# A change to a kernel

A Trainium2 kernel in raw Bass. Each change is traced through the code before it is run; then its result is given, and at the end why.

## The inputs

From the reference program:

~~~python
D_MODEL = 1024
BATCH = 1
SEQ = 256
DEPTH = 2
ML_HEADS = 4
ML_DIM = 128
ML_WIDTH = ML_HEADS * ML_DIM
ML_CHUNK = 64
CONV_W = 4
AT_HEADS = 8
AT_KV_HEADS = 2
AT_DIM = 64
AT_WIDTH = AT_HEADS * AT_DIM
KV_WIDTH = AT_KV_HEADS * AT_DIM
IDX_HEADS = 4
IDX_DIM = 64
TOPK_MAX = 256
Q_BLOCK = 128
ROPE_THETA = 500000.0
D_FF_DENSE = 2816
N_EXPERTS = 8
TOP_K_EXPERTS = 2
D_FF_EXPERT = 3584
ALPHA = (2 * DEPTH) ** 0.25
BETA = (8 * DEPTH) ** -0.25
LN_EPS = 1e-5
N_DENSE = (DEPTH + 1) // 2
N_MOE = DEPTH // 2
PROJ_SIZES = (ML_WIDTH, ML_WIDTH, ML_WIDTH, ML_WIDTH, ML_HEADS, ML_HEADS,
              AT_WIDTH, KV_WIDTH, KV_WIDTH, IDX_HEADS * IDX_DIM, IDX_DIM, IDX_HEADS)
D_IN_PROJ = sum(PROJ_SIZES)
kernel_name = "hybrid_mlstm_dsa_moe_deepnorm"
_drawn_inputs = setup_inputs
def setup_inputs(seed: int = 0) -> dict:
    key = jax.random.key(seed)
    ks = jax.random.split(key, 24)
    def nrm(k, shape, scale):
        return jax.random.normal(k, shape, jnp.float32) * scale
    return {
        "x": nrm(ks[0], (BATCH, SEQ, D_MODEL), 1.0),
        "w_in": nrm(ks[1], (DEPTH, D_MODEL, D_IN_PROJ), D_MODEL ** -0.5),
        "ml_conv_w": nrm(ks[2], (DEPTH, CONV_W, 2 * ML_WIDTH), CONV_W ** -0.5),
        "ml_conv_b": nrm(ks[3], (DEPTH, 2 * ML_WIDTH), 0.02),
        "ml_i_b": nrm(ks[4], (DEPTH, ML_HEADS), 0.1),
        "ml_f_b": 3.0 + jnp.linspace(0.0, 3.0, ML_HEADS, dtype=jnp.float32)[None, :] + nrm(ks[5], (DEPTH, ML_HEADS), 0.1),
        "ml_norm_g": 1.0 + nrm(ks[6], (DEPTH, ML_WIDTH), 0.02),
        "idx_k_norm_g": 1.0 + nrm(ks[7], (DEPTH, IDX_DIM), 0.02),
        "idx_k_norm_b": nrm(ks[8], (DEPTH, IDX_DIM), 0.02),
        "w_out": nrm(ks[9], (DEPTH, D_MODEL, D_MODEL), BETA * D_MODEL ** -0.5),
        "ln1_g": 1.0 + nrm(ks[10], (DEPTH, D_MODEL), 0.02),
        "ln1_b": nrm(ks[11], (DEPTH, D_MODEL), 0.02),
        "ln2_g": 1.0 + nrm(ks[12], (DEPTH, D_MODEL), 0.02),
        "ln2_b": nrm(ks[13], (DEPTH, D_MODEL), 0.02),
        "ffn_w_gate": nrm(ks[14], (N_DENSE, D_MODEL, D_FF_DENSE), D_MODEL ** -0.5),
        "ffn_w_up": nrm(ks[15], (N_DENSE, D_MODEL, D_FF_DENSE), D_MODEL ** -0.5),
        "ffn_w_down": nrm(ks[16], (N_DENSE, D_FF_DENSE, D_MODEL), BETA * D_FF_DENSE ** -0.5),
        "moe_w_router": nrm(ks[17], (N_MOE, D_MODEL, N_EXPERTS), D_MODEL ** -0.5),
        "moe_b_router": nrm(ks[18], (N_MOE, N_EXPERTS), 0.01),
        "moe_w_gate": nrm(ks[19], (N_MOE, N_EXPERTS, D_MODEL, D_FF_EXPERT), D_MODEL ** -0.5),
        "moe_w_up": nrm(ks[20], (N_MOE, N_EXPERTS, D_MODEL, D_FF_EXPERT), D_MODEL ** -0.5),
        "moe_w_down": nrm(ks[21], (N_MOE, N_EXPERTS, D_FF_EXPERT, D_MODEL), BETA * D_FF_EXPERT ** -0.5),
    }
def setup_inputs(seed=0):
    import zlib
    import numpy as np
    out = dict(_drawn_inputs(seed))
    spreads = {}
    factors = {'ml_conv_b': 7.637,
     'ml_i_b': 49.613,
     'ml_norm_g': 6.923,
     'idx_k_norm_g': 28.959,
     'idx_k_norm_b': 51.626,
     'moe_b_router': 13.079}
    for name, (base, spread) in spreads.items():
        noise = np.random.default_rng([zlib.crc32(name.encode()), seed]).standard_normal(out[name].shape)
        drawn = base * np.exp(spread * noise) if base else spread * noise
        out[name] = jnp.asarray(drawn.astype(out[name].dtype))
    for name, factor in factors.items():
        out[name] = (out[name] * factor).astype(out[name].dtype)
    return out
~~~

## The kernel

This version passes the check below. Parts that the changes do not touch are left out, as marked.

~~~python
from contextlib import ExitStack
import numpy as np
import concourse.bass as bass
from concourse import mybir
F32 = mybir.dt.float32
F32R = mybir.dt.float32r
I32 = mybir.dt.int32
U32 = mybir.dt.uint32
ALU = mybir.AluOpType
ACT = mybir.ActivationFunctionType
AX = mybir.AxisListType
P = 128
SEQ, D = 256, 1024
T = SEQ // P
KT = D // P
DEPTH = 2
ML_H, ML_D = 4, 128
ML_W = ML_H * ML_D
CONV = 4
AT_H, AT_KV, AT_D = 8, 2, 64
IDX_H = 4
# ... lines 22 to 27 left out
C_MQ, C_MK, C_MV, C_MO = 0, ML_W, 2 * ML_W, 3 * ML_W
C_GATE = 4 * ML_W
C_END = C_GATE + 2 * ML_H + AT_H * AT_D + 2 * AT_KV * AT_D + (IDX_H + 1) * AT_D + IDX_H
# ... lines 31 to 40 left out
CH = 512
# ... lines 42 to 69 left out
def build_program(nc, x, w_in, w_out, ffn_gate, ffn_up, ffn_down, w_router, b_router, moe_gate, moe_up, moe_down,
                  feat_params, row_params, ln_params, consts, out):
    with ExitStack() as ctx:
        def sb(name, shape, dt=F32):
# ... lines 74 to 76 left out
        def layer_sem(name):
            return [sem(f"{name}_{l}") for l in range(DEPTH)]
        x_tok = sb("x_tok", [P, T, D])
        xT = sb("xT", [P, KT, SEQ])
# ... lines 81 to 86 left out
        xs = sb("xs", [P, 2, KT, SEQ], F32R)
# ... lines 88 to 156 left out
        bank = [ctx.enter_context(nc.psum_tensor(f"bank{i}", [P, CH], F32)) for i in range(2)]
        hid_ps = ctx.enter_context(nc.psum_tensor("bank23", [P, T, CH], F32))
        bank += [hid_ps[:, t, :] for t in range(T)]
        bank += [ctx.enter_context(nc.psum_tensor(f"bank{i}", [P, CH], F32)) for i in range(4, 8)]
# ... lines 161 to 165 left out
        ones = cst[:, K_ONES:K_ONES + SEQ]
# ... lines 167 to 171 left out
        tile0_mm = sem("tile0_mm")
        xs_hi, xs_lo = sem("xs_hi"), sem("xs_lo")
        slot_full = [sem(f"slot_full{i}") for i in range(NSLOT)]
# ... lines 175 to 183 stand in the diff
        itr_mm, itr_ev = layer_sem("itr_mm"), layer_sem("itr_ev")
        idx_mm, idx_ev, idx_used = layer_sem("idx_mm"), layer_sem("idx_ev"), layer_sem("idx_used")
        atr_mm, atr_ev = layer_sem("atr_mm"), layer_sem("atr_ev")
        gate_row, gtr_mm, gtr_ev = layer_sem("gate_row"), layer_sem("gtr_mm"), layer_sem("gtr_ev")
        vo_mm, v_ev, o_ev, og_ok = layer_sem("vo_mm"), layer_sem("v_ev"), layer_sem("o_ev"), layer_sem("og_ok")
        mrow_mm, mls_mm, ml_e, ml_d, ml_p, num_mm, mix_ml = (
            layer_sem(n) for n in ("mrow_mm", "mls_mm", "ml_e", "ml_d", "ml_p", "num_mm", "mix_ml"))
        sc_mm, sc_max, sc_exp, ptr_mm, pt_ok, pv_mm, mix_at = (
            layer_sem(n) for n in ("sc_mm", "sc_max", "sc_exp", "ptr_mm", "pt_ok", "pv_mm", "mix_at"))
        mtr_mm, op_mm = layer_sem("mtr_mm"), layer_sem("op_mm")
        half_read = layer_sem("half_read")
        hi_ok, lo_ok, w_read = sem("hi_ok"), sem("lo_ok"), sem("w_read")
# ... lines 196 to 204 left out
        sel_ok, ga_mm, ga_hi, ga_lo, st_mm, st_ev, eo_lo, eo_hi, back_mm, y_add = (
            sem(n) for n in ("sel_ok", "ga_mm", "ga_hi", "ga_lo", "st_mm", "st_ev", "eo_lo", "eo_hi", "back_mm", "y_add"))
        def by_k(m, r0, c0, c1, k):
# ... lines 208 to 230 stand in the diff
                n_split += 1
                add(by_k(w_out[l], i * 2 * P, 0, D, 2), (lo_ok, n_split))
            if l == 0:
                FIRST_DENSE, SPLIT_DENSE = len(stream), n_split
                downs = []
                for c, w in DENSE:
                    for m in (ffn_gate[0], ffn_up[0]):
                        parts = [(0, 4), (CH, 4)] if w == CH else [(0, KT)]
                        for r0, k in parts:
                            n_split += 1
                            add(by_k(m, r0, c, c + w, k), (lo_ok, n_split))
                    for d in downs:
                        n_split += 1
                        add(d, (lo_ok, n_split))
                    v = ffn_down[0, c:c + w, :].rearrange("(p j) n -> p j n", p=P)
                    downs = [(v[:, j:j + 2, :], 2, D) for j in range(0, w // P, 2)]
                for d in downs:
                    n_split += 1
                    add(d, (lo_ok, n_split))
                N_DENSE = n_split - SPLIT_DENSE
        N_STREAM, N_SPLIT = len(stream), n_split
        def slot_view(s, k, n):
            return ring[:, s, 0:k * n].rearrange("p (k n) -> p k n", k=k)
        def chunk_view(n):
# ... lines 255 to 260 stand in the diff
        for j in range(TURN):
            for c in range(UNITS + 1):
                for part in ("gate", "up") if c < UNITS else ():
                    ORDER += [(j, c, part, 0), (j, c, part, 1)]
# ... lines 265 to 271 left out
        wd_v = moe_down.rearrange("a e (c p j) n -> p (a e) c j n", p=P, j=CH // P)
        class Run:
            def __init__(self, first, split0, shapes, it=0):
                self.first, self.split0, self.shapes, self.it = first, split0, shapes, it
            def raw(self, i):
                return ring[:, (self.first + i) % NSLOT, :]
            def parts(self, i):
                k, n = self.shapes[i % len(self.shapes)]
                return [split[:, (self.split0 + i) % NSPLIT, h, 0:k * n].rearrange("p (k n) -> p k n", k=k)
                        for h in range(2)]
            def wait_full(self, eng, i):
                n = self.first + i
# ... lines 284 to 292 stand in the diff
            return Run(N_STREAM, N_SPLIT, [(2, D) if o[2] == "down" else (4, CH) for o in ORDER], it)
        def dense_stops():
            i, stops = 0, []
            for c in range(len(DENSE) + 1):
                for part in ("gate", "up") if c < len(DENSE) else ():
                    n = 2 if DENSE[c][1] == CH else 1
                    stops.append((part, c, list(range(i, i + n))))
                    i += n
                if c:
                    n = 2 if DENSE[c - 1][1] == CH else 1
                    stops.append(("down", c - 1, list(range(i, i + n))))
                    i += n
            return stops
        def turn_stops(j):
            i, stops = j * PER_TURN // TURN, []
            for c in range(UNITS + 1):
                for part in ("gate", "up") if c < UNITS else ():
                    stops.append((part, c, [i, i + 1]))
                    i += 2
                if c:
                    stops.append(("down", c - 1, [i, i + 1]))
# ... lines 314 to 319 left out
        def _(sp):
            for t in range(T):
                sp.dma_start(x_tok[:, t], x[0, t * P:(t + 1) * P, :]).then_inc(in_x[t], 16)
            for n, (src, _, _, _) in enumerate(stream):
                if n >= NSLOT:
                    sp.wait_ge(*stream[n - NSLOT][3])
                sp.dma_start(chunk_view(n), src).then_inc(slot_full[n % NSLOT], 16)
            def turn(it, pair):
                for i, (j, c, part, half) in enumerate(ORDER):
                    e = bass.ds(pair * TURN + j, 1)
                    n = N_STREAM + i
                    if isinstance(it, int) and i < NSLOT:
                        sp.wait_ge(*stream[n - NSLOT][3])
                    else:
                        sp.wait_ge(lo_ok, it * PER_TURN + (N_SPLIT + i - NSLOT + 1))
                    if part == "down":
                        src, k, w = wd_v[:, e, c, 2 * half:2 * half + 2], 2, D
                    else:
                        m = wg_v if part == "gate" else wu_v
                        src, k, w = m[:, e, 4 * half:4 * half + 4, c * CH:(c + 1) * CH], 4, CH
# ... lines 340 to 354 left out
        def _(pool):
            pool.dma_start(ident, consts[:, K_ID:K_ID + P]).then_inc(in_ident, 16)
            pool.wait_ge(xt_ready, 2)
# ... lines 358 to 382 left out
        def _(pe):
            mm = nc.tensor.matmul
            tr = nc.tensor.transpose
            def x_transposes(stage):
                for t in range(T):
                    if stage:
                        pe.wait_ge(x_ready, (stage - 1) * T + t + 1)
# ... lines 390 to 392 left out
                    for h in range(2):
# ... lines 394 to 396 left out
                        i.then_inc(xt_mm, 1)
            def token_halves(l, n, banks, done, halves=(0, 1)):
                for half in halves:
                    wait_chunk(pe, n + half)
                    w = chunk_view(n + half)
                    for t in range(T):
                        for j in range(4):
                            i = mm(banks[t][:, :], xT[:, 4 * half + j, t * P:(t + 1) * P], w[:, j, :],
                                   start=half == 0 and j == 0, stop=half == 1 and j == 3)
                        if half:
# ... lines 407 to 424 stand in the diff
                    ah, al = a(kk)
                    mm(o, ah, hi[:, kk, cols], start=first and kk == 0, stop=False)
# ... lines 427 to 451 stand in the diff
                    for t in range(T):
                        i = tr(bank[0][:, f * SEQ + t * P:f * SEQ + (t + 1) * P],
                               att[:, t, A_IQ + f * P:A_IQ + (f + 1) * P], ident)
                i.then_inc(itr_mm[l], 1)
                pe.wait_ge(dup_ok[l], T)
# ... lines 457 to 463 stand in the diff
                    for t in range(T):
                        o = (0, P)[t]
                        i = mm(bank[h][:, o:o + (t + 1) * P], iqT[a:a + AT_D, h // 2, t * P:(t + 1) * P],
# ... lines 467 to 470 left out
                pe.wait_ge(qk_ev[l], 4)
                for f in range(4):
                    for t in range(T):
                        i = tr(bank[4 + f // 2][:, (f % 2) * SEQ + t * P:(f % 2) * SEQ + (t + 1) * P],
# ... lines 475 to 477 left out
                for g in range(AT_KV):
                    for t in range(T):
                        i = tr(bank[6][:, g * SEQ + t * P:g * SEQ + (t + 1) * P],
# ... lines 481 to 489 left out
                token_halves(l, c0 + 9, bank[0:2], vo_mm[l])
# ... lines 491 to 505 left out
                for h in range(ML_H):
# ... lines 507 to 515 left out
                    mm(d[1], mld[:, h, 2 * P:3 * P], one, start=False, stop=True).then_inc(num_mm[l], 1)
# ... lines 517 to 538 left out
                def values(h):
# ... lines 540 to 543 left out
                    o = slice(h * AT_D, (h + 1) * AT_D)
                    pT = probsT[:, h % 3]
                    mm(bank[4][:, o], pT[:, 0:P], att[:, 0, v:v + AT_D], start=True, stop=True)
                    mm(bank[5][:, o], pT[:, P:2 * P], att[:, 0, v:v + AT_D], start=True, stop=False)
                    mm(bank[5][:, o], pT[:, 2 * P:3 * P], att[:, 1, v:v + AT_D], start=False, stop=True
# ... lines 549 to 555 left out
                for h in range(AT_H + 4):
                    if h == 2:
                        token_halves(l, c0 + 11, bank[2:4], vo_mm[l], halves=(1,))
                    if h < AT_H:
                        scores(h)
                    if 2 <= h < AT_H + 2:
                        prob_transposes(h - 2)
                    if h >= 4:
                        values(h - 4)
# ... lines 565 to 577 stand in the diff
                        i = product(bank[g][:, :], run, q,
                                    lambda kk: [xs[:, m, 2 * q + kk, t * P:(t + 1) * P] for m in range(2)], 2,
                                    slice(c * CH, (c + 1) * CH), q == 0, q == 3)
                        if q == 3 and g < 3:
                            i.then_inc(op_mm[l], 1)
                    i.then_inc(w_read, 1)
# ... lines 584 to 588 left out
            def units(run, stops, base, n_units, tiles, x_of, width, first_gate=None, last_up=None):
                def transposes(u):
                    pe.wait_ge(h_ok, base + (u + 1))
# ... lines 592 to 597 left out
                for part, u, chunks in stops:
                    w = width(u)
                    if part == "down" and u == n_units - 1:
                        transposes(u)
                    if part == "gate":
                        pe.wait_ge(g_silu, base + u)
                    elif part == "up":
                        if u:
                            pe.wait_ge(ht_lo, base + u)
                        else:
                            pe.wait_ge(h_ok, base + u)
                    else:
                        pe.wait_ge(ht_lo, base + (u + 1))
                    for n, i in enumerate(chunks):
                        pe.wait_ge(lo_ok, run.count(i + 1))
                        k = run.shapes[i][0]
                        for t in range(tiles):
                            if part == "down":
                                for half in range(2):
                                    r = product(bank[4 + 2 * t + half][:, :], run, i,
                                                lambda kk: [hs[:, t, m, 2 * n + kk, :] for m in range(2)], k,
                                                slice(half * CH, (half + 1) * CH), u == 0 and n == 0,
# ... lines 620 to 622 left out
                            else:
                                r = product(bank[(0 if part == "gate" else 2) + t][:, 0:w], run, i,
                                            lambda kk: x_of(t, 4 * n + kk), k, slice(0, w), n == 0,
                                            n == len(chunks) - 1)
                        r.then_inc(w_read, 1)
                        if part == "gate" and n == 0 and u:
                            transposes(u - 1)
                    if part == "gate" and u == 0 and first_gate:
                        first_gate()
# ... lines 632 to 638 stand in the diff
            def router():
                pe.wait_ge(xt_ready, 12)
                pe.wait_ge(in_rows, 48)
                for t in range(T):
                    for k in range(KT):
                        i = mm(bank[0][:, t * NEXP:(t + 1) * NEXP], xT[:, k, t * P:(t + 1) * P], wr[:, k, :],
                               start=k == 0, stop=k == KT - 1)
                i.then_inc(rt_mm, 1)
                pe.wait_ge(rt_mask, 1)
                mm(bank[1][:, 0:8], triu, routed[:, 0, :], start=True, stop=True).then_inc(ga_mm, GA0)
                mm(bank[1][:, 8:16], ones[:, 0:P], routed[:, 0, :], start=True, stop=False)
                mm(bank[1][:, 8:16], triu, routed[:, 1, :], start=False, stop=True).then_inc(st_mm, ST0)
                mm(bank[1][:, 16:24], ones[:, 0:P], routed[:, 0, :], start=True, stop=False)
                mm(bank[1][:, 16:24], ones[:, 0:P], routed[:, 1, :], start=False, stop=True).then_inc(rk_mm, 1)
            def gather(E):
                pe.wait_ge(sel_ok, E * 2 + 1)
                for h in range(2):
                    for kk in range(4):
                        k = 4 * h + kk
                        for t in range(T):
                            i = mm(bank[6 + h][:, kk * P:(kk + 1) * P], x_tok[:, t, k * P:(k + 1) * P],
                                   sel[:, t, :], start=t == 0, stop=t == T - 1)
                    i.then_inc(ga_mm, 1)
            def experts(it, final=False):
                for j in range(TURN):
# ... lines 664 to 678 left out
                    for half in range(2):
                        pe.wait_ge((eo_lo, eo_hi)[half], E + 1)
                        for t in range(T):
                            mm(bank[BACK[2 * half + t]][:, :], selT[:, t, :], eo[:, half * CH:(half + 1) * CH],
# ... lines 683 to 700 left out
                experts(2 * TURNS - 1, final=True)
        @block.scalar
        def _(act):
# ... lines 704 to 719 stand in the diff
                act.wait_ge(ln_v[l], step + 1)
                fn(r, r, ACT.Exp, scale=-0.5).then_inc(rs_ok[l], 1)
            def norm_rsqrt(l, which):
                for t in range(T):
                    rsqrt_start(l, 2 + T * which + t, mv[:, t, 1:2], rs[:, t:t + 1])
            def split_hi(run, i):
                run.wait_full(act, i)
                if run.split0 + i >= NSPLIT:
                    act.wait_ge(w_read, run.count(i - NSPLIT + 1))
                k, n = run.shapes[i % len(run.shapes)]
# ... lines 730 to 745 stand in the diff
                           bias=feat[0:ML_H, l, PC_I:PC_I + 1]).then_inc(gate_ev[l], 1)
                        fn(gate[0:ML_H, 1, :], bank[4][0:ML_H, SEQ:2 * SEQ], ACT.Identity,
                           bias=feat[0:ML_H, l, PC_F:PC_F + 1]).then_inc(gate_ev[l], 1)
                        act.wait_ge(gate_ev[l], 2)
                        fn(gate[0:ML_H, 2, :], gate[0:ML_H, 1, :], ACT.Abs).then_inc(gate_ev[l], 1)
                        act.wait_ge(gate_ev[l], 3)
                        fn(gate[0:ML_H, 2, :], gate[0:ML_H, 2, :], ACT.Exp, scale=-1.0).then_inc(gate_ev[l], 1)
                        act.wait_ge(gate_ev[l], 4)
# ... lines 754 to 759 stand in the diff
                act.wait_ge(itr_mm[l], 2)
                copy(ikT, bank[1][:, 0:SEQ]).then_inc(itr_ev[l], 1)
                q_or_k(l, 2)
# ... lines 763 to 768 left out
                for b in range(3):
                    act.wait_ge(atr_mm[l], b + 1)
                    dst = aqT[:, 2 * b:2 * b + 2] if b < 2 else akT
                    copy(dst, bank[4 + b][:, :].rearrange("p (f s) -> p f s", f=2)).then_inc(atr_ev[l], 1)
                act.wait_ge(gtr_mm[l], 1)
                copy(gT, bank[7][:, 0:T * ML_H].rearrange("p (t h) -> p t h", t=T)).then_inc(gtr_ev[l], 1)
# ... lines 775 to 780 left out
                for t in range(T):
                    act.wait_ge(vo_mm[l], t + 1)
                    copy(v_tok[:, t], bank[t][:, :]).then_inc(v_ev[l], 1)
# ... lines 784 to 786 left out
                split_hi(out_run(l), 0)
                def mix_hi(g):
                    t, half, b = MIX_TR[g]
                    act.wait_ge(mtr_mm[l], g + 1)
                    copy(xs[:, 0, 4 * half:4 * half + 4, t * P:(t + 1) * P],
                         bank[b][:, :].rearrange("p (k n) -> p k n", k=4)).then_inc(xs_hi, 1)
# ... lines 793 to 810 left out
                split_hi(out_run(l), 3)
                for i in range(2):
                    split_hi(turn_run(0) if l else dense_run(), i)
                norm_rsqrt(l, 0)
                x_evacuate(2 * l + 1)
            def units(run, stops, base, n_units, tiles, width, last, first_gate=None, last_up=None):
                def hidden(u):
                    act.wait_ge(ht_mm, base + (u + 1))
                    w = width(u) // P
                    copy(hs[:, 0:tiles, 0, 0:w, :], hidden_banks(tiles, w)).then_inc(ht_hi, 1)
                for part, u, chunks in stops:
                    if part == "down" and u == n_units - 1:
                        hidden(u)
                    for n, i in enumerate(chunks):
                        if i + 2 < last:
                            split_hi(run, i + 2)
                        if part == "gate" and n == 0 and u:
                            hidden(u - 1)
                    if part == "gate":
                        act.wait_ge(w_read, run.count(chunks[-1] + 1))
# ... lines 831 to 834 left out
                    if part == "gate" and u == 0 and first_gate:
                        first_gate()
                    if part == "up" and u == n_units - 1 and last_up:
                        last_up()
# ... lines 839 to 844 stand in the diff
                for h in range(2):
                    act.wait_ge(ga_mm, E * 2 + (GA0 + h + 1))
                    copy(xs[:, 0, 4 * h:4 * h + 4, 0:P], bank[6 + h][:, :].rearrange("p (k n) -> p k n", k=4)
                         ).then_inc(ga_hi, 1)
            def experts(it, final=False):
                run = turn_run(it)
                for j in range(TURN):
                    E = it * TURN + j
                    more_to_come = not (final and j == TURN - 1)
                    def choice_transposed():
                        act.wait_ge(st_mm, E + (ST0 + 1))
                        copy(selT, bank[1][:, 0:SEQ].rearrange("p (t n) -> p t n", t=T)).then_inc(st_ev, 1)
                    units(run, turn_stops(j), it * (TURN * UNITS) + (len(DENSE) + j * UNITS), UNITS, 1,
                          lambda u: CH, PER_TURN if final else 2 * PER_TURN,
# ... lines 859 to 865 stand in the diff
            act.wait_ge(rt_diff, 1)
            fn(g2[:, :, 0:1], g2[:, :, 0:1], ACT.Exp).then_inc(rt_exp, 1)
            gathered_hi(0)
# ... lines 869 to 873 left out
            with act.If(again > 0):
                for i in range(2):
                    split_hi(turn_run(TURNS), i)
# ... lines 877 to 882 left out
        def _(dve):
            ts, tt, stt = nc.vector.tensor_scalar, nc.vector.tensor_tensor, nc.vector.scalar_tensor_tensor
# ... lines 885 to 893 left out
            def rsqrt_finish(l, n_step, v, r, a, b):
                dve.wait_ge(rs_ok[l], n_step + 1)
                link(stt(a, v, eps, r, ALU.add, ALU.mult))
                link(stt(b, a, -0.5, r, ALU.mult, ALU.mult))
                link(stt(r, b, 1.5, r, ALU.add, ALU.mult))
            def layer_norm(l, which, src, sums=None):
                for t in range(T):
                    s = [step(sums(t, h)) if sums else None for h in range(2)]
                    for h in range(2):
                        if sums:
                            after(s[h])
                        s[h] = step(nc.vector.bn_stats(stats[:, t, h, :], src[:, t, h * CH:(h + 1) * CH]))
# ... lines 906 to 908 left out
                for t in range(T):
                    c = slice(t, t + 1)
                    dve.wait_ge(var_ok[l], 3 + T * which + t)
                    rsqrt_finish(l, 2 + T * which + t, mv[:, t, 1:2], rs[:, c], nt[:, 0, c], nt[:, 1, c])
                    link(stt(x_tok[:, t], src[:, t], mv[:, t, 0:1], ln[:, 0], ALU.subtract, ALU.mult))
                    stt(x_tok[:, t], x_tok[:, t], rs[:, c], ln[:, 1], ALU.mult, ALU.add).then_inc(x_ready, 1)
                dve.wait_ge(x_ready, (2 * l + which + 1) * T)
            def split_lo(run, i):
                dve.wait_ge(hi_ok, run.count(i + 1))
                k, n = run.shapes[i % len(run.shapes)]
# ... lines 919 to 927 stand in the diff
            def rotate(l, h0, n):
                heads = att[:, :, A_Q:A_IW].rearrange("p t (h n) -> p t h n", n=AT_D)[:, :, h0:h0 + n]
                x1, x2 = heads[:, :, :, 0:ROT], heads[:, :, :, ROT:2 * ROT]
                table = [cst[:, a:a + T * ROT].rearrange("p (t r) -> p t r", t=T).unsqueeze(2)
                         .to_broadcast([P, T, n, ROT]) for a in (K_COS, K_SIN)]
                r = [b[:, :, 0:n, :] for b in rope]
                for i, (a, b) in enumerate(((x1, 0), (x2, 1), (x2, 0), (x1, 1))):
                    s = step(tt(r[i], a, table[b], ALU.mult))
                after(s)
                step(tt(x1, r[0], r[1], ALU.subtract))
                after(steps[0])
                tt(x2, r[2], r[3], ALU.add).then_inc(roped[l], 1)
                dve.wait_ge(roped[l], 1 if h0 else 2)
            def conv(l, half):
                dve.wait_ge(qk_ev[l], 2 * half + 2)
                f0 = half * ML_H
                for j in range(CONV):
                    for f in range(f0, f0 + ML_H):
                        w = feat[:, l, PC_W + f * CONV + j:PC_W + f * CONV + j + 1]
                        if j == 0:
                            s = step(ts(qk[:, f], pre[:, f, 0:SEQ], w, feat[:, l, PC_B + f:PC_B + f + 1],
                                        ALU.mult, ALU.add))
                        elif j < CONV - 1 or f < f0 + ML_H - 1:
                            after(s - ML_H + 1)
                            s = step(stt(qk[:, f], pre[:, f, j:j + SEQ], w, qk[:, f], ALU.mult, ALU.add))
# ... lines 953 to 972 left out
            def gates(l):
# ... lines 974 to 980 left out
                tt(r[2], r[3], r[1], ALU.add).then_inc(gate_row[l], 1)
            def choose(l):
                part = [slice(0, P), slice(P, 3 * P)]
# ... lines 984 to 996 left out
                for r in range(TOPK // 8):
                    src = iscore if r == 0 else left
# ... lines 999 to 1008 left out
            def mlstm(l):
                dve.wait_ge(gtr_ev[l], 2)
                for h in range(ML_H):
# ... lines 1012 to 1015 left out
                    stt(mld[:, h, SEQ:SEQ + P], causalT[:, SEQ:SEQ + P], gT[:, 1, h:h + 1], m[:, P:SEQ],
                        ALU.add, ALU.subtract).then_inc(ml_e[l], 1)
# ... lines 1018 to 1024 left out
            def mlstm_norm_start(l):
# ... lines 1026 to 1032 left out
                s = step(tt(rden, den, rden2, ALU.max))
# ... lines 1034 to 1037 left out
                link(tt(rden, rden, emT, ALU.max))
                link(nc.vector.reciprocal(rden, rden))
                link(tt(rden2, rden, rden, ALU.mult))
                tt(var[:, 0:T * ML_H], mv[:, :, 1], rden2.rearrange("p t h -> p (t h)"), ALU.mult
                   ).then_inc(var_ok[l], 1)
            def mlstm_norm_end(l):
# ... lines 1044 to 1046 left out
                link(tt(rs[:, :], rs[:, :], rden.rearrange("p t h -> p (t h)"), ALU.mult))
                for t in range(T):
                    for h in range(ML_H):
                        i = t * ML_H + h
                        s = step(ts(mix[:, t, h * ML_D:(h + 1) * ML_D], num[t][h], mv[:, i, 0:1], rs[:, i:i + 1],
                                    ALU.subtract, ALU.mult))
                dve.wait_ge(og_ok[l], T)
                after(s)
# ... lines 1055 to 1065 stand in the diff
                conv(l, 1)
                mlstm(l)
                def masked(h):
                    b = h % 3
# ... lines 1070 to 1072 left out
                    for t in range(T):
                        o = slice(0, P) if t == 0 else slice(P, 3 * P)
                        s = step(nc.vector.tensor_tensor_reduce(
                            out=probs[:, b, o], in0=bank[h % 3][:, o], in1=choice[:, o], scale=1.0, scalar=TAKEN,
                            op0=ALU.add, op1=ALU.max, accum_out=rmax[:, b, t:t + 1]))
# ... lines 1078 to 1084 left out
                split_lo(out_run(l), 0)
# ... lines 1086 to 1111 left out
                def residual(t, c):
# ... lines 1113 to 1115 left out
                    else:
                        dve.wait_ge(w_read, out_run(l).count(4))
                    half = x_tok[:, t, c * CH:(c + 1) * CH]
                    return stt(half, half, ALPHA, bank[g][:, :], ALU.mult, ALU.add)
                layer_norm(l, 0, x_tok, residual)
                if l:
                    split_lo(turn_run(0), 1)
            def units(run, stops, base, n_units, tiles, width, last, second_gate=None, last_up=None):
                def hidden(u):
                    dve.wait_ge(ht_hi, base + (u + 1))
                    w = width(u) // P
                    tt(hs[:, 0:tiles, 1, 0:w, :], hidden_banks(tiles, w), hs[:, 0:tiles, 0, 0:w, :].bitcast(F32),
                       ALU.subtract).then_inc(ht_lo, 1)
                for part, u, chunks in stops:
                    if part == "down" and u == n_units - 1:
                        hidden(u)
                    for n, i in enumerate(chunks):
                        if i + 2 < last:
                            split_lo(run, i + 2)
                        if part == "gate" and n == 0 and u:
                            hidden(u - 1)
                    if part == "up":
                        dve.wait_ge(g_silu, base + (u + 1))
                        dve.wait_ge(w_read, run.count(chunks[-1] + 1))
                        w = width(u)
                        for t in range(tiles):
                            i = tt(hid[:, t, 0:w], silu[:, t, 0:w], bank[2 + t][:, 0:w], ALU.mult)
                        i.then_inc(h_ok, 1)
                    if part == "gate" and u == 1 and second_gate:
                        second_gate()
# ... lines 1146 to 1160 stand in the diff
                    half = x_tok[:, t, c * CH:(c + 1) * CH]
                    return stt(half, half, ALPHA, bank[4 + 2 * t + c][:, :], ALU.mult, ALU.add)
                layer_norm(0, 1, x_tok, residual)
            def route():
                dve.wait_ge(rt_mm, 1)
                for t in range(T):
                    s = step(tt(lg[:, t], bank[0][:, t * NEXP:(t + 1) * NEXP], br[:], ALU.add))
# ... lines 1168 to 1171 left out
                tt(g2[:, :, 0:1], m8[:, :, 1:2], m8[:, :, 0:1], ALU.subtract).then_inc(rt_diff, 1)
# ... lines 1173 to 1180 left out
                tt(routed[:, :, :], oh[:, :, 0], oh[:, :, 1], ALU.add).then_inc(rt_mask, 1)
                dve.wait_ge(rt_exp, 1)
                link(ts(g2[:, :, 1:2], g2[:, :, 0:1], 1.0, None, ALU.add))
                link(nc.vector.reciprocal(g2[:, :, 1:2], g2[:, :, 1:2]))
                link(tt(g2[:, :, 2:3], g2[:, :, 0:1], g2[:, :, 1:2], ALU.mult))
# ... lines 1186 to 1207 left out
            def gathered_lo(E):
                for h in range(2):
                    dve.wait_ge(ga_hi, E * 2 + (h + 1))
                    k = slice(4 * h, 4 * h + 4)
                    tt(xs[:, 1, k, 0:P], bank[6 + h][:, :].rearrange("p (k n) -> p k n", k=4),
                       xs[:, 0, k, 0:P].bitcast(F32), ALU.subtract).then_inc(ga_lo, 1)
            def experts(it, pair, final=False):
                run = turn_run(it)
                for j in range(TURN):
# ... lines 1217 to 1222 left out
                    dve.wait_ge(w_read, run.count((j + 1) * PER_TURN // TURN))
                    nc.vector.tensor_copy(eo[:, CH:D], bank[5][:, :]).then_inc(eo_hi, 1)
                    dve.wait_ge(y_add, E * 4 + Y0)
                    for half in range(2):
                        for t in range(T):
                            g = 2 * half + t
                            dve.wait_ge(back_mm, E * 4 + (g + 1))
                            part = y[:, t, half * CH:(half + 1) * CH]
                            tt(part, part, bank[BACK[g]][:, :], ALU.add).then_inc(y_add, 1)
# ... lines 1232 to 1244 left out
            with dve.If(again > 0):
                ts(rank[:, :, :], rank[:, :, :], -float(P), None, ALU.add).then_inc(rank_ok, 1)
# ... lines 1247 to 1256 left out
_OUTS = [((1, SEQ, D), "float32")]
def kernel(x, w_in, ml_conv_w, ml_conv_b, ml_i_b, ml_f_b, ml_norm_g, idx_k_norm_g, idx_k_norm_b, w_out,
# ... lines 1259 to 1282 left out
    shape, dtype = _OUTS[0]
# ... lines 1284 to 1287 left out
~~~

## The check

Each version is built for the chip and then run in the instruction-level simulator with its race detector on. The run must end, and the outputs must be finite and agree with the reference within bounds. A version can fail by a data race, a semaphore race, a deadlock, NaN or inf, wrong values, a read of memory that it has not written, or a refusal by the build. The simulator fills memory that was never written with NaN and refuses most reads of bytes that still belong to an earlier tile.

## Change 1, to the kernel above

~~~diff
--- before.py
+++ after.py
@@ -175,9 +175,9 @@
         dstep = sem("dstep")
         xt_mm, xt_ready = sem("xt_mm"), sem("xt_ready")
         x_ready = sem("x_ready")
-        proj_mm, proj_ev = layer_sem("proj_mm"), layer_sem("proj_ev")
+        proj_t0, proj_ev = layer_sem("proj_t0"), layer_sem("proj_ev")
         gate_mm, gate_ev = layer_sem("gate_mm"), layer_sem("gate_ev")
-        qk_mm, qk_ev = layer_sem("qk_mm"), layer_sem("qk_ev")
+        qk_ev = layer_sem("qk_ev")
         conv_y, conv_ok = layer_sem("conv_y"), layer_sem("conv_ok")
         var_ok, ln_v, rs_ok = layer_sem("var_ok"), layer_sem("ln_v"), layer_sem("rs_ok")
         roped, dup_ok = layer_sem("roped"), layer_sem("dup_ok")
@@ -208,23 +208,23 @@
             return m[r0:r0 + k * P, c0:c1].rearrange("(k p) n -> p k n", p=P), k, c1 - c0
         DENSE = [(c, min(CH, FF_DENSE - c)) for c in range(0, FF_DENSE, CH)]
         UNITS = FF_EXPERT // CH
-        stream, FIRST_IN, FIRST_OUT = [], [], []
+        stream, FIRST_IN, FIRST_OUT, SPLIT_IN = [], [], [], []
         def add(chunk, read):
             stream.append((*chunk, read))
         n_split = 0
         for l in range(DEPTH):
             m = w_in[l]
             FIRST_IN.append(len(stream))
-            for c in range(2):
-                c0 = C_GATE + c * CH
-                add(by_k(m, 0, c0, c0 + CH, 4), (half_read[l], c + 1))
-                add(by_k(m, CH, c0, c0 + CH, 4), (proj_mm[l], 2 * (c + 1)))
-            add(by_k(m, 0, C_GATE + 2 * CH, C_END, KT), (proj_mm[l], 6))
-            for i in range(4):
-                add(by_k(m, 0, C_MQ + i * SEQ, C_MQ + (i + 1) * SEQ, KT), (qk_mm[l], i + 1))
+            SPLIT_IN.append(n_split)
+            parts = [by_k(m, r0, C_GATE + c * CH, C_GATE + (c + 1) * CH, 4) for c in range(2) for r0 in (0, CH)]
+            parts.append(by_k(m, 0, C_GATE + 2 * CH, C_END, KT))
+            parts += [by_k(m, 0, C_MQ + i * SEQ, C_MQ + (i + 1) * SEQ, KT) for i in range(4)]
+            for chunk in parts:
+                n_split += 1
+                add(chunk, (lo_ok, n_split))
             for c in range(2):
                 c0 = C_MV + c * CH
-                add(by_k(m, 0, c0, c0 + CH, 4), (half_read[l], c + 3))
+                add(by_k(m, 0, c0, c0 + CH, 4), (half_read[l], c + 1))
                 add(by_k(m, CH, c0, c0 + CH, 4), (vo_mm[l], 2 * (c + 1)))
             FIRST_OUT.append(len(stream))
             for i in range(4):
@@ -255,6 +255,7 @@
             return slot_view(n % NSLOT, stream[n][1], stream[n][2])
         def wait_chunk(eng, n):
             eng.wait_ge(slot_full[n % NSLOT], 16 * (n // NSLOT + 1))
+        XS_IN, XS_MIX, XS_DENSE = (0, 12), (4, 16), 8
         TURN = 2
         TURNS = NEXP // TURN
         ORDER = []
@@ -284,9 +285,13 @@
                 eng.wait_ge(slot_full[n % NSLOT], self.it * (16 * FILLS) + 16 * (n // NSLOT + 1))
             def count(self, i):
                 return self.it * PER_TURN + (self.split0 + i)
+        N_IN = 9
+        def in_run(l):
+            first = FIRST_IN[l]
+            return Run(first, SPLIT_IN[l], [c[1:3] for c in stream[first:first + N_IN]])
         def out_run(l):
             first = FIRST_OUT[l]
-            return Run(first, (0, N_SPLIT - 4)[l], [c[1:3] for c in stream[first:first + 4]])
+            return Run(first, SPLIT_IN[l] + N_IN, [c[1:3] for c in stream[first:first + 4]])
         def dense_run():
             return Run(FIRST_DENSE, SPLIT_DENSE, [stream[FIRST_DENSE + i][1:3] for i in range(N_DENSE)])
         def turn_run(it):
@@ -407,18 +412,6 @@
                             i.then_inc(done, 1)
                     if not half:
                         i.then_inc(half_read[l], 1)
-            def feature_pairs(l, n, first):
-                for pair in range(2):
-                    wait_chunk(pe, n + pair)
-                    w = chunk_view(n + pair)
-                    j = first + pair
-                    if j >= 2:
-                        pe.wait_ge(qk_ev[l], j - 1)
-                    for f in range(2):
-                        for k in range(KT):
-                            i = mm(bank[5 + j % 2][:, f * SEQ:(f + 1) * SEQ], w[:, k, f * P:(f + 1) * P],
-                                   xT[:, k, :], start=k == 0, stop=k == KT - 1)
-                    i.then_inc(qk_mm[l], 1)
             def product(o, run, i, a, k, cols, first, last):
                 hi, lo = run.parts(i)
                 for kk in range(k):
@@ -427,25 +420,47 @@
                     mm(o, ah, lo[:, kk, cols], start=False, stop=False)
                     r = mm(o, al, hi[:, kk, cols], start=False, stop=last and kk == k - 1)
                 return r
+            def split_columns(l, i, banks, first, last):
+                run = in_run(l)
+                k, w = run.shapes[i]
+                k0 = 0 if first else KT - k
+                pe.wait_ge(lo_ok, run.count(i + 1))
+                for t in range(T):
+                    r = product(banks[t][:, 0:w], run, i,
+                                lambda kk: [xs[:, m, k0 + kk, t * P:(t + 1) * P] for m in range(2)], k,
+                                slice(0, w), first, last)
+                    if last and t == 0:
+                        r.then_inc(proj_t0[l], 1)
+                r.then_inc(w_read, 1)
+            def feature_pairs(l, first):
+                run = in_run(l)
+                for j in range(first, first + 2):
+                    i = N_IN - 4 + j
+                    pe.wait_ge(lo_ok, run.count(i + 1))
+                    if j >= 2:
+                        pe.wait_ge(qk_ev[l], j - 1)
+                    hi, lo = run.parts(i)
+                    for f in range(2):
+                        o, cols = bank[5 + j % 2][:, f * SEQ:(f + 1) * SEQ], slice(f * P, (f + 1) * P)
+                        for k in range(KT):
+                            mm(o, hi[:, k, cols], xs[:, 0, k, :], start=k == 0, stop=False)
+                            mm(o, hi[:, k, cols], xs[:, 1, k, :], start=False, stop=False)
+                            r = mm(o, lo[:, k, cols], xs[:, 0, k, :], start=False, stop=k == KT - 1)
+                    r.then_inc(w_read, 1)
             def attention(l):
                 c0 = FIRST_IN[l]
+                pe.wait_ge(xs_lo, XS_IN[l] + 4)
+                for i in range(4):
+                    split_columns(l, i, bank[i // 2 * 2:i // 2 * 2 + 2], i % 2 == 0, i % 2 == 1)
+                pe.wait_ge(proj_ev[l], T)
                 pe.wait_ge(xt_ready, 4 * (l + 1))
-                for c in range(2):
-                    token_halves(l, c0 + 2 * c, bank[2 * c:2 * c + 2], proj_mm[l])
-                pe.wait_ge(proj_ev[l], T)
                 for m in range(2):
                     for t in range(T):
                         i = tr(bank[4][0:ML_H, m * SEQ + t * P:m * SEQ + (t + 1) * P],
                                att[:, t, m * ML_H:(m + 1) * ML_H], ident)
                 i.then_inc(gate_mm[l], 1)
-                wait_chunk(pe, c0 + 4)
-                for t in range(T):
-                    w = chunk_view(c0 + 4)
-                    for k in range(KT):
-                        i = mm(bank[t][:, 0:w.shape[2]], xT[:, k, t * P:(t + 1) * P], w[:, k, :],
-                               start=k == 0, stop=k == KT - 1)
-                    i.then_inc(proj_mm[l], 1)
-                feature_pairs(l, c0 + 5, 0)
+                split_columns(l, 4, bank[0:2], True, True)
+                feature_pairs(l, 0)
                 pe.wait_ge(proj_ev[l], 6)
                 pe.wait_ge(roped[l], 1)
                 for f in range(2):
@@ -457,7 +472,7 @@
                 for t in range(T):
                     i = tr(bank[1][:, t * P:(t + 1) * P], ikdup[:, t].rearrange("p c n -> p (c n)"), ident)
                 i.then_inc(itr_mm[l], 1)
-                feature_pairs(l, c0 + 7, 2)
+                feature_pairs(l, 2)
                 pe.wait_ge(itr_ev[l], 2)
                 for h in range(IDX_H):
                     a = AT_D * (h % 2)
@@ -565,13 +580,13 @@
                     if h == 5:
                         mix_transposes(0)
                     if h == 8:
-                        pe.wait_ge(xs_lo, 8 * l + 1)
+                        pe.wait_ge(xs_lo, XS_MIX[l] + 1)
                         mix_transposes(1)
-                pe.wait_ge(xs_lo, 8 * l + 2)
+                pe.wait_ge(xs_lo, XS_MIX[l] + 2)
                 run = out_run(l)
                 for q in range(4):
                     if q == 2:
-                        pe.wait_ge(xs_lo, 8 * l + 4)
+                        pe.wait_ge(xs_lo, XS_MIX[l] + 4)
                     pe.wait_ge(lo_ok, run.count(q + 1))
                     for g in range(4):
                         t, c = divmod(g, 2)
@@ -632,7 +647,7 @@
                     if part == "up" and u == n_units - 1 and last_up:
                         last_up()
             def dense():
-                pe.wait_ge(xs_lo, 8)
+                pe.wait_ge(xs_lo, XS_DENSE + 4)
                 units(dense_run(), dense_stops(), 0, len(DENSE), T,
                       lambda t, k: [xs[:, m, k, t * P:(t + 1) * P] for m in range(2)], lambda u: DENSE[u][1])
                 x_transposes(2)
@@ -704,16 +719,21 @@
             copy = nc.scalar.copy
             def fn(out_, in_, f, **kw):
                 return nc.scalar.activation(out_, in_, f, **kw)
-            def x_evacuate(stage):
-                for t in range(T):
-                    for h in range(2):
-                        act.wait_ge(xt_mm, 4 * stage + 2 * t + h + 1)
-                        src = bank[4 + 2 * t + h][:, :].rearrange("p (k n) -> p k n", k=4)
-                        k = slice(4 * h, 4 * h + 4)
-                        if stage == 1:
-                            copy(xs[:, 0, k, t * P:(t + 1) * P], src).then_inc(xs_hi, 1)
-                        else:
-                            copy(xT[:, k, t * P:(t + 1) * P], src).then_inc(xt_ready, 1)
+            def x_evacuate(stage, then=None):
+                def evacuate(part, signal, lo_read=None):
+                    for t in range(T):
+                        for h in range(2):
+                            if lo_read is not None:
+                                act.wait_ge(xs_lo, lo_read + 2 * t + h + 1)
+                            act.wait_ge(xt_mm, 4 * stage + 2 * t + h + 1)
+                            copy(part[:, 4 * h:4 * h + 4, t * P:(t + 1) * P],
+                                 bank[4 + 2 * t + h][:, :].rearrange("p (k n) -> p k n", k=4)).then_inc(signal, 1)
+                if stage < 3:
+                    evacuate(xs[:, 0], xs_hi)
+                if then:
+                    then()
+                if stage != 1:
+                    evacuate(xT, xt_ready, XS_IN[stage // 2] if stage < 3 else None)
             def rsqrt_start(l, step, v, r):
                 act.wait_ge(var_ok[l], step + 1)
                 fn(r, v, ACT.Ln, bias=eps).then_inc(ln_v[l], 1)
@@ -730,16 +750,28 @@
                 copy(run.parts(i)[0], run.raw(i)[:, 0:k * n].rearrange("p (k n) -> p k n", k=k)).then_inc(hi_ok, 1)
             def q_or_k(l, first):
                 for j in range(first, first + 2):
-                    act.wait_ge(qk_mm[l], j + 1)
+                    act.wait_ge(w_read, in_run(l).count(N_IN - 3 + j))
                     copy(pre[:, 2 * j:2 * j + 2, CONV - 1:], bank[5 + j % 2][:, :].rearrange("p (f s) -> p f s", f=2)
                          ).then_inc(qk_ev[l], 1)
+                    if j == 0:
+                        split_hi(in_run(l), 8)
             def attention(l):
+                run = in_run(l)
+                for i in (2, 3):
+                    split_hi(run, i)
                 for g in range(6):
                     c, t = divmod(g, 2)
                     w = min(CH, AW - c * CH)
-                    act.wait_ge(proj_mm[l], g + 1)
+                    if t == 0:
+                        act.wait_ge(proj_t0[l], c + 1)
+                    else:
+                        act.wait_ge(w_read, run.count((2, 4, 5)[c]))
                     copy(att[:, t, c * CH:c * CH + w], bank[g % 4][:, 0:w]).then_inc(proj_ev[l], 1)
+                    if g == 1:
+                        split_hi(run, 4)
+                        split_hi(run, 5)
                     if g == 3:
+                        split_hi(run, 6)
                         act.wait_ge(gate_mm[l], 1)
                         act.wait_ge(in_const, 32)
                         fn(gate[0:ML_H, 0, :], bank[4][0:ML_H, 0:SEQ], ACT.Identity,
@@ -754,6 +786,7 @@
                         fn(gate[0:ML_H, 2, :], gate[0:ML_H, 2, :], ACT.Ln, bias=cst[0:ML_H, K_ONES:K_ONES + 1]
                            ).then_inc(gate_ev[l], 1)
                 rsqrt_start(l, 0, var[:, 0:T], rs[:, 0:T])
+                split_hi(run, 7)
                 q_or_k(l, 0)
                 act.wait_ge(itr_mm[l], 1)
                 copy(iqT, bank[0][:, :].rearrange("p (f s) -> p f s", f=2)).then_inc(itr_ev[l], 1)
@@ -839,6 +872,8 @@
             def dense():
                 run = dense_run()
                 units(run, dense_stops(), 0, len(DENSE), T, lambda u: DENSE[u][1], N_DENSE)
+                for i in range(2):
+                    split_hi(in_run(1), i)
                 norm_rsqrt(0, 1)
                 x_evacuate(2)
             def gathered_hi(E):
@@ -859,7 +894,8 @@
                           choice_transposed, (lambda: gathered_hi(E + 1)) if more_to_come else None)
                     act.wait_ge(w_read, run.count((j + 1) * PER_TURN // TURN))
                     copy(eo[:, 0:CH], bank[4][:, :]).then_inc(eo_lo, 1)
-            x_evacuate(0)
+            x_evacuate(0, lambda: split_hi(in_run(0), 0))
+            split_hi(in_run(0), 1)
             attention(0)
             dense()
             attention(1)
@@ -919,9 +955,16 @@
                 hi, lo = run.parts(i)
                 tt(lo, run.raw(i)[:, 0:k * n].rearrange("p (k n) -> p k n", k=k), hi.bitcast(F32), ALU.subtract
                    ).then_inc(lo_ok, 1)
+            def x_lo(base):
+                for g in range(4):
+                    t, h = divmod(g, 2)
+                    dve.wait_ge(xs_hi, base + g + 1)
+                    k, n = slice(4 * h, 4 * h + 4), slice(t * P, (t + 1) * P)
+                    tt(xs[:, 1, k, n], bank[4 + g][:, :].rearrange("p (k n) -> p k n", k=4),
+                       xs[:, 0, k, n].bitcast(F32), ALU.subtract).then_inc(xs_lo, 1)
             def mix_lo(l, g):
                 t, half, b = MIX_TR[g]
-                dve.wait_ge(xs_hi, 8 * l + g + 1)
+                dve.wait_ge(xs_hi, XS_MIX[l] + g + 1)
                 k, n = slice(4 * half, 4 * half + 4), slice(t * P, (t + 1) * P)
                 tt(xs[:, 1, k, n], bank[b][:, :].rearrange("p (k n) -> p k n", k=4),
                    xs[:, 0, k, n].bitcast(F32), ALU.subtract).then_inc(xs_lo, 1)
@@ -1055,11 +1098,17 @@
                 step(tt(mix[:, 0, 0:ML_W], mix[:, 0, 0:ML_W], og[:, 0], ALU.mult))
                 tt(mix[:, 1, 0:ML_W], mix[:, 1, 0:ML_W], og[:, 1], ALU.mult).then_inc(mix_ml[l], 1)
             def attention(l):
+                x_lo(XS_IN[l])
+                run = in_run(l)
+                for i in range(l, 7):
+                    split_lo(run, i)
                 link(nc.vector.memset(pre[:, :, 0:CONV - 1], 0.0))
                 dve.wait_ge(proj_ev[l], 6)
                 index_norm(l)
                 rotate(l, (A_IQ - A_Q) // AT_D, IDX_H + 1)
+                split_lo(run, 7)
                 gates(l)
+                split_lo(run, 8)
                 rotate(l, 0, AT_H + AT_KV)
                 conv(l, 0)
                 choose(l)
@@ -1146,15 +1195,11 @@
                     if part == "up" and u == n_units - 1 and last_up:
                         last_up()
             def dense():
-                for g in range(4):
-                    t, h = divmod(g, 2)
-                    dve.wait_ge(xs_hi, 4 + g + 1)
-                    k, n = slice(4 * h, 4 * h + 4), slice(t * P, (t + 1) * P)
-                    tt(xs[:, 1, k, n], bank[4 + g][:, :].rearrange("p (k n) -> p k n", k=4),
-                       xs[:, 0, k, n].bitcast(F32), ALU.subtract).then_inc(xs_lo, 1)
+                x_lo(XS_DENSE)
                 run = dense_run()
                 split_lo(run, 1)
                 units(run, dense_stops(), 0, len(DENSE), T, lambda u: DENSE[u][1], N_DENSE)
+                split_lo(in_run(1), 0)
                 def residual(t, c):
                     if c == 0:
                         dve.wait_ge(*((tile0_mm, 1), (w_read, run.count(N_DENSE)))[t])
~~~

### Trace

1. The hunks, in the diff's order.
   - Semaphores: `proj_mm` becomes `proj_t0`, and `qk_mm` goes.
   - Stream: nine input chunks per layer become split chunks freed by `lo_ok`. `SPLIT_IN` is new, and the `half_read` targets drop from c+3 to c+1.
   - Constants `XS_IN`, `XS_MIX`, `XS_DENSE`; new `in_run`; `out_run` gets a new split base.
   - PE: `split_columns` and a new `feature_pairs` read `xs` and `split`, and write banks 0-3 and 5-6. The `xs_lo` targets are renumbered.
   - ACT: `x_evacuate` writes `xs` and then `xT`. `split_hi` calls are spread through attention and dense, and the waits move to `w_read` and `proj_t0`.
   - DVE: `x_lo` is new, and `split_lo` calls are placed in attention and dense.

2. Split numbering. Layer 0 has `SPLIT_IN[0]` = 0, chunks 0..8 signal `lo_ok` 1..9, and the output chunks signal 10..13. `out_run(0)` starts at 0+9 = 9, and `SPLIT_DENSE` = 13. Layer 1 starts at S = 13+`N_DENSE`, its output run at S+9, and `N_SPLIT` = S+13. `turn_run` starts at `N_SPLIT`, right after. Every split chunk gets one `hi_ok`, one `lo_ok` and one `w_read`, so the counters agree.

3. Order of `split_hi` on ACT. Layer 0: chunk 0 as `then`, 1 after `x_evacuate`, 2 and 3 at entry, 4 and 5 after g=1, 6 at g=3, 7 before `q_or_k(l, 0)`, 8 after j=0. Layer 1: 0 and 1 in `dense()`, then the same. DVE runs `range(l,7)`, then 7 and 8; `split_lo(in_run(1), 0)` in dense covers the missing chunk 0. Nothing is skipped or doubled.

4. Could the split ring deadlock? `NSPLIT` is in a left-out line; the tightest reading consistent with two chunks of lookahead is 2.
   - Chunk 2 waits for `w_read` 1 and chunk 3 for 2. PE supplies these from chunks 0 and 1, already split.
   - Chunks 4 and 5 wait for 3 and 4. PE computes chunks 2 and 3 into banks 2-3 without needing `proj_ev`.
   - Chunk 6 waits for 5, which is chunk 4 on PE. Before it PE needs `proj_ev` 2 (g=0,1, issued earlier) and `xt_ready`. Both are met.
   - Chunk 7 waits for 6, which is pair j=0; its low part is in DVE's first loop.
   - Chunk 8 waits for 7, which is j=1; `split_lo` 6 needs only `split_hi` 6.
   
   No cycle appears. A larger `NSPLIT` only loosens the waits.

5. DVE against ACT in that stretch. DVE finishes `split_lo` 6 and then waits for `proj_ev` 6. ACT reaches g=5 on `w_read` count(5), which is chunk 4. `rsqrt_start(l, 0, ...)` needs `var_ok` from `index_norm`, which precedes DVE's `split_lo(run, 7)`. ACT's `split_hi` 7 follows, and `split_lo` 8 waits for ACT after the j=0 copy, which depends only on chunk 5. PE's `feature_pairs(l, 2)` needs those low parts and blocks neither. This closes.

6. ACT waits, by number. `(2,4,5)[c]` gives counts 2, 4, 5 for g=1, 3, 5, meaning chunks 1, 3, 4 are complete. `proj_t0` rises at chunks 1, 3, 4 on t=0, reaching 1, 2, 3 for g=0, 2, 4. `count(N_IN - 3 + j)` gives 6, 7, 8, 9 for chunks 5..8. Each increment sits on the last matmul of its group, and the Trainium skill's page "TensorE: Matmul & The Clock Gate" states that matmuls complete in program order. Each counter here has a single raising engine.

7. `xs_hi` and `xs_lo` sequence: stage 0 gives 1-4, mix 0 gives 5-8, stage 1 gives 9-12, stage 2 gives 13-16, mix 1 gives 17-20. Stage 3 adds none, by `if stage < 3`. The bases 0, 4, 8, 12, 16 match `XS_IN`, `XS_MIX` and `XS_DENSE`. PE waits for 4, then 5, 6, 8, then 12, 16, 17, 18, 20. All are reachable and in order.

8. Can ACT's xT copy meet DVE's `x_lo` read in one bank? The Trainium skill's page "PSUM — Partial Sum Buffer" counts even two reads as a collision. ACT's second pass waits for `lo_read + 2 * t + h + 1` before it reads bank 4+2t+h, the value which `x_lo` sets after reading that same bank. Stage 2 uses `XS_IN[1]` = 12. `x_lo` itself waits for `xs_hi`, hence for ACT's first read. The pair is ordered both ways.

9. Bank reuse by PE. Gate transposes write bank 4 after `xt_ready` 4(l+1): stage 0 gives 4, stage 2 gives 8. `feature_pairs` writes banks 5 and 6 behind the same wait; j=2 and j=3 wait for `qk_ev` 1 and 2. Chunk 4 overwrites banks 0-1 after `proj_ev` 2. Banks 2-3 are untouched until after `proj_ev` 6. In layer 1 the first write to bank 0 follows `xs_lo` 16, beyond all dense reads. Stage 1 has no xT pass, and PE's `XS_DENSE + 4` = 12 protects banks 4-7. `router` still gets `xt_ready` 12 from stage 3.

10. Does a mix copy overwrite `xs` while the projections read it? `mix_hi` waits for `mtr_mm`, raised by PE after all feature pairs, and `mix_lo` follows `xs_hi`. Stage 2's `xs` writes wait for `xt_mm` 9.., raised after the dense matmuls. The split slot overwritten by `split_hi` is guarded by `w_read`, and the low half by `hi_ok` after that.

11. Raw slots and the SP queue. A slot frees on its chunk's `lo_ok`, which follows both readers. V/O chunks use `half_read` 1 and 2: the input projection no longer calls `token_halves`, and its two V/O first halves raise exactly 1 and 2. Each load waits for an older chunk only. `NSLOT` is left out, but no prefetch above reaches more than two chunks beyond the chunk PE is consuming.

12. Dense tail. ACT's `split_hi(in_run(1), 0)` and `1` need at most `w_read` S, all dense chunks, which PE delivers without layer norm. DVE's `split_lo` 0 then passes, and `layer_norm` meets `norm_rsqrt` afterwards. No cross wait results.

13. Values and operands. For i even, k0 = 0; for i odd, k0 = 8-4 = 4; for i=4, k=8 and k0=0. The start flag falls on the first half only, and the stop on the last. Chunk 4's width is 1100-1024 = 76, equal to ACT's w. In `feature_pairs` the three products hi·hi, hi·x_lo, lo·x_hi are all present, with weights stationary and [P, 256] outputs. f=1's start clears only bits, and f=0 is complete. Both operands are F32R as in the passing `product`. Dropping lo·lo is a tiny error, though top-k selection of index scores could flip near a tie; the printed lines show no sign that the bound is exceeded.

14. Pool waits for `xt_ready` 2, which now comes after `xs_lo` 2. That path needs only `ident`, loaded before the wait, plus SP's loads of `x_tok` and its chunks, so it delays and does not block.

15. Weighing. No certain fault was found. The riskiest new access is ACT's second read of banks 4-7 beside DVE's `x_lo`, closed by `act.wait_ge(xs_lo, lo_read + 2 * t + h + 1)`. What remains is selection sensitivity to the split products and waits in left-out lines. The forecast is that the version passes.

Verdict before the run: it passes the check (chance of passing: 84 in 100).

### Result

The version passed the check.

## Why change 1 passed

A near version failed with a data race:

~~~text
PsumBankConflict: PSUM bank conflict (core 0): Activation READ(bank4) and the earlier DVE READ(bank4) both use PSUM bank 4, partitions 0-31, and nothing orders them: the earlier instruction is DVE instruction #1 and engine Activation is only synchronized with DVE instructions through #0.
Prior Instruction I-11842 : DVE TensorTensor wait:S[xs_hi]>=1 out=[dt.float32r@xs_set+2048:[[4096, 128], [256, 4], [1, 128]]] in=[dt.float32@bank4_set:[[512, 128], [1, 512]], dt.float32@xs_set:[[4096, 128], [256, 4], [1, 128]]] op=AluOpType.subtract  update:S[xs_lo]++1
[cut]
~~~

From that version to this one:

~~~diff
--- before.py
+++ after.py
@@ -721,7 +721,9 @@
                 return nc.scalar.activation(out_, in_, f, **kw)
             def x_evacuate(stage, then=None):
-                def evacuate(part, signal):
+                def evacuate(part, signal, lo_read=None):
                     for t in range(T):
                         for h in range(2):
+                            if lo_read is not None:
+                                act.wait_ge(xs_lo, lo_read + 2 * t + h + 1)
                             act.wait_ge(xt_mm, 4 * stage + 2 * t + h + 1)
                             copy(part[:, 4 * h:4 * h + 4, t * P:(t + 1) * P],
@@ -732,5 +734,5 @@
                     then()
                 if stage != 1:
-                    evacuate(xT, xt_ready)
+                    evacuate(xT, xt_ready, XS_IN[stage // 2] if stage < 3 else None)
             def rsqrt_start(l, step, v, r):
                 act.wait_ge(var_ok[l], step + 1)
~~~

The tightest place is the double evacuation of banks 4 to 7 in stages 0 and 2. ACT copies each bank to `xs[:, 0]` and raises `xs_hi`. DVE's `x_lo` then waits for `xs_hi` and reads the same bank for the subtraction. ACT reads the bank again for `xT`. `xs_hi` orders only DVE's read after ACT's first read.

The return edge is `act.wait_ge(xs_lo, lo_read + 2 * t + h + 1)`. For stage 0 the targets are 1 to 4. For stage 2, `XS_IN[1]` is 12, so they are 13 to 16. `x_lo` raises each value on the subtraction that reads bank 4+2t+h. Stage 1 has no `xT` pass, and stage 3 has no `xs` pass.

The near version lacks that wait. Its message names an Activation read of bank 4 and a DVE TensorTensor that waits for `xs_hi` and raises `xs_lo`, and says that nothing orders them. The Activation read is likely the `xT` copy of t = 0, h = 0. The deciding rule, that two engines' reads of one bank and quadrant conflict, is in the message and in the Trainium skill's page "PSUM — Partial Sum Buffer", which reports wrong data from such reads on trn2. A chip run of the near version: not run.

The trace in hindsight. The forecast was right. Step 8 decided it: it found the second ACT read, applied the rule to two reads, and closed it with the line that the near version lacks. 

Steps 4 and 11 rested on `NSPLIT` and `NSLOT`, step 5 on the body of `index_norm`, step 13 on the dtype of `split`, and step 14 on Pool's other waits; none of these is printed. The pass settles, for the simulated run, the doubts about deadlock, about the renumbered `w_read` and `xs_lo` targets, and about step 13's top-k selection near a tie.

To carry over. When a change makes one engine read a PSUM bank a second time while another engine reads it after the first, check for a semaphore back from that other reader before the second read, with its target computed for every stage.
